# A change to a kernel

A Trainium2 kernel in Tile. Each change is traced through the code before it is run; then its result is given, and at the end why.

## The inputs

From the reference program:

~~~python
D_MODEL = 1024
BATCH = 1
SEQ = 1024
DEPTH = 1
N_META = 16
CONV_K = 4
RMS_EPS = 1e-6
L2_EPS = 1e-6
D_FF = 4 * D_MODEL
N_BRANCH = 3
GDN_HEADS = 8
GDN_DK = 128
GDN_DV = 128
GDN_CHUNK = 64
GDN_QK_W = GDN_HEADS * GDN_DK
GDN_V_W = GDN_HEADS * GDN_DV
SSD_HEADS = 16
SSD_HEAD_DIM = 64
SSD_INNER = SSD_HEADS * SSD_HEAD_DIM
SSD_GROUPS = 4
SSD_HPG = SSD_HEADS // SSD_GROUPS
SSD_STATE = 128
SSD_CHUNK = 128
SSD_CONV_DIM = SSD_INNER + 2 * SSD_GROUPS * SSD_STATE
SWA_Q_HEADS = 16
SWA_KV_HEADS = 4
SWA_REP = SWA_Q_HEADS // SWA_KV_HEADS
SWA_HEAD_DIM = 64
SWA_WINDOW = 128
SWA_Q_W = SWA_Q_HEADS * SWA_HEAD_DIM
SWA_KV_W = SWA_KV_HEADS * SWA_HEAD_DIM
IN_SIZES = (GDN_QK_W, GDN_QK_W, GDN_V_W, GDN_V_W, GDN_HEADS, GDN_HEADS,
            SSD_INNER, SSD_CONV_DIM, SSD_HEADS,
            SWA_Q_W, SWA_KV_W, SWA_KV_W,
            N_BRANCH * D_MODEL)
IN_W = sum(IN_SIZES)
kernel_name = "hybrid_gdn_ssd_swa_sink_block"
_first_inputs = setup_inputs
~~~

The reference program's inputs, by name, type and shape:

~~~text
x: float32 [1, 1024, 1024]
meta_tokens: float32 [16, 1024]
norm1_w: float32 [1, 1024]
w_in: float32 [1, 1024, 11808]
gdn_conv_w: float32 [1, 4, 3072]
gdn_a_log: float32 [1, 8]
gdn_dt_bias: float32 [1, 8]
gdn_norm_w: float32 [1, 128]
ssd_conv_w: float32 [1, 4, 2048]
ssd_conv_b: float32 [1, 2048]
ssd_dt_bias: float32 [1, 16]
ssd_a_log: float32 [1, 16]
ssd_d: float32 [1, 16]
ssd_norm_w: float32 [1, 1024]
swa_sinks: float32 [1, 16]
w_proj_gdn: float32 [1, 1024, 1024]
w_proj_ssd: float32 [1, 1024, 1024]
w_proj_swa: float32 [1, 1024, 1024]
w_out: float32 [1, 1024, 1024]
norm2_w: float32 [1, 1024]
w_up: float32 [1, 1024, 4096]
w_down: float32 [1, 4096, 1024]
final_norm_w: float32 [1024]
~~~

## The kernel

This version passes the check below. Parts that the changes do not touch are left out, as marked.

~~~python
from contextlib import ExitStack
import concourse.bass as bass
import concourse.tile as tile
from concourse import mybir
from concourse.masks import make_identity
F32 = mybir.dt.float32
F32R = mybir.dt.float32r
U32 = mybir.dt.uint32
AF = mybir.ActivationFunctionType
ALU = mybir.AluOpType
AX = mybir.AxisListType
PSUM = bass.MemoryType.PSUM
DRAM = bass.MemoryType.DRAM
P = 128
D = 1024
KT = D // P
SEQ = 1024
META = 16
T = SEQ + META
NB = SEQ // P
NC = NB + 1
GH = 8
SH = 16
SG = 4
NFF = 32
L2E = 1e-6
RMSE = 1e-6
CH_ALL = ((0, 348), (348, 346), (694, 346))
HALVES = ((0, 528), (528, T))
CH_REAL = ((META, 512), (META + 512, 512))
C_CONVG = 0
C_CONVS = C_CONVG + 96
C_CONVB = C_CONVS + 64
C_N1 = C_CONVB + 16
C_N2 = C_N1 + 8
C_GNW = C_N2 + 8
C_SNW = C_GNW + 1
C_DSK = C_SNW + 8
NCOL = C_DSK + 8
W_G = 0
W_S = 32
W_A = 56
W_M = 68
KW = SEQ + 4 * META
NM = 17
NPR = NFF // 2
HOIST = 2
WL, WR, WY, WS = 1800, 3200, 2000, 2200
def cs(c):
    return 0 if c == 0 else META + (c - 1) * P
class Trunk:
    def __init__(self, ctx, tc, I, out):
        self.ctx, self.tc, self.nc, self.I, self.out = ctx, tc, tc.nc, I, out
        nc = self.nc
        self.const = ctx.enter_context(tc.tile_pool(name="const", bufs=1))
        self.wst = ctx.enter_context(tc.tile_pool(name="wst", bufs=2))
        self.dram = ctx.enter_context(tc.tile_pool(name="scr", bufs=1, space=DRAM))
        self.pmm = ctx.enter_context(tc.tile_pool(name="pmm", bufs=3, space=PSUM))
        self.pcr = ctx.enter_context(tc.tile_pool(name="pcr", bufs=3, space=PSUM))
# ... lines 60 to 63 left out
        self.ident = const.tile([P, P], F32, name="ident")
        make_identity(nc, self.ident)
        self.tri = const.tile([P, P], F32, name="tri")
# ... lines 67 to 69 left out
        self.ones = const.tile([P, 1], F32, name="ones")
        nc.gpsimd.memset(self.ones, 1.0)
        self.pneg = const.tile([P, 16], F32, name="pneg")
        nc.gpsimd.memset(self.pneg, -0.5)
        self.ppos = const.tile([P, 16], F32, name="ppos")
        nc.gpsimd.memset(self.ppos, 0.5)
        self.cols = const.tile([P, NCOL], F32, name="cols")
        nc.scalar.dma_start(self.cols, I["cols"])
        self.hnw = const.tile([P, 9], F32, name="hnw")
        nc.vector.tensor_scalar(self.hnw, self.cols[:, C_GNW:C_GNW + 9], 0.5, None, op0=ALU.mult)
        self.hdk = const.tile([P, 8], F32, name="hdk")
        nc.vector.tensor_scalar(self.hdk, self.cols[:, C_DSK:C_DSK + 8], 0.5, None, op0=ALU.mult)
        self.sink = const.tile([P, SH], F32, name="sink")
        nc.scalar.dma_start(self.sink, I["sinks"].broadcast_to([P, SH]))
        self.yd = [self.dram.tile([KT, P, SEQ], F32, name=f"yd{b}") for b in range(3)]
        self.gad = self.dram.tile([3 * KT, P, SEQ], F32, name="gad")
        self.acd = self.dram.tile([NPR, 7, P, 512], F32, name="acd")
        self.hd = self.dram.tile([NB, P, D], F32, name="hd")
        self.rowd = self.dram.tile([32, NC, P], F32, name="rowd")
        self.ald = self.dram.tile([32, NC], F32, name="ald")
        self.frd = self.dram.tile([SG, NB, P], F32, name="frd")
    def open_psum(self):
        self.pbx.close()
        self.pbr = self.pbx.enter_context(self.tc.tile_pool(name="pbr", bufs=2, space=PSUM, reuse_waits="tile"))
    def pb(self, name):
        return self.pbr.tile([P, 512], F32, name=name, tag="pb", bufs=2)
    def pd(self, name):
        return self.pdr.tile([P, 512], F32, name=name, tag="pd", bufs=2)
    def pc(self, name):
        return self.pcr.tile([P, 512], F32, name=name, tag="pc", bufs=3)
    def split_w(self, src, name):
        nc = self.nc
        wr = self.wst.tile([P, KT, P], F32, name=name + "r", tag="wr")
        nc.sync.dma_start(wr.rearrange("p k c -> p (k c)"), src)
        wh = self.wst.tile([P, KT, P], F32R, name=name + "h", tag="wh")
        nc.scalar.activation(wh, wr, AF.Copy)
        wl = self.wst.tile([P, KT, P], F32R, name=name + "l", tag="wl")
        nc.gpsimd.tensor_tensor(wl, wr, wh.bitcast(F32), op=ALU.subtract)
        return wh, wl
    def half(self, tag, bufs, name, dt=F32R, pool=None):
        return (pool or self.lp).tile([P, 512], dt, name=name, tag=tag, bufs=bufs)
    def split_half(self, src, name, place, eng):
        nc = self.nc
        r = self.half("r", 4, name + "r", F32)
        nc.sync.dma_start(r, src)
        h, l = place(name + "h"), place(name + "l")
        nc.scalar.activation(h, r, AF.Copy)
        eng.tensor_tensor(l, r, h.bitcast(F32), op=ALU.subtract)
        return h, l
    def gemm(self, w, h, chunks, name, ptag="mm", bufs=3):
        nc = self.nc
        wh, wl = w
        hh, hl = h
        for c0, n in chunks:
            ps = self.pmm.tile([P, 512], F32, name=name, tag=ptag, bufs=3)
            seq = ((wh, hh), (wh, hl), (wl, hh))
            for i, (a, b) in enumerate(seq):
                for k in range(KT):
                    nc.tensor.matmul(ps[:, 0:n], a[:, k, :], b[k][:, c0:c0 + n],
# ... lines 129 to 131 left out
    def weave(self, steps):
        self.co, self.room = steps, 0
    def tick(self, n):
        if self.co is None:
            return
        self.room -= n
        if self.room <= 0:
            co, self.co = self.co, None
            w = next(co, None)
            if w is not None:
                self.co, self.room = co, w
    def drain(self):
        co, self.co = self.co, None
        if co is not None:
            for _ in co:
                pass
    def proj(self, t, chunks, name):
        w = self.split_w(self.I["win"][t], name)
        return self.gemm(w, (self.hnh, self.hnl), chunks, name)
    def stage_norm(self):
        nc, tc = self.nc, self.tc
        hnh = self.hn.tile([P, KT, T], F32R, name="hnh")
        hnl = self.hn.tile([P, KT, T], F32R, name="hnl")
# ... lines 155 to 157 left out
        n1b = xp.tile([P, D], F32, name="n1b", bufs=1)
        nc.scalar.dma_start(n1b, self.I["n1row"].broadcast_to([P, D]))
        ss = xp.tile([P, NC], F32, name="xss", bufs=1)
        nc.vector.memset(ss, 1.0)
        rs = xp.tile([P, NC], F32, name="xrs", bufs=1)
        xts = []
        for c in range(NC):
            n = META if c == 0 else P
            xt = xp.tile([P, D], F32, name="xt", bufs=NC)
# ... lines 167 to 169 left out
            sq = xp.tile([P, D], F32, name="xsq", bufs=1)
            nc.scalar.activation(sq[0:n], xt[0:n], AF.Square, accum_out=ss[0:n, c:c + 1])
        for c in range(NC):
# ... lines 173 to 179 left out
            xn = xp.tile([P, D], F32, name="xn", bufs=3)
# ... lines 181 to 195 left out
    def stage_small(self):
        nc, tc = self.nc, self.tc
        const = self.c2
        R = 32
        self.ngam = const.tile([P, NC, R], F32, name="ngam")
        self.eg = const.tile([P, NC, R], F32, name="eg")
        self.neg = const.tile([P, NC, GH], F32, name="neg")
        self.tail = const.tile([P, NC, R], F32, name="tail")
        self.egl = const.tile([P, R, NC], F32, name="egl")
        self.beta = const.tile([P, NC, GH], F32, name="beta")
        self.dt8 = const.tile([P, NC, SH], F32, name="dt8")
        sp = self.sp
        self.val = sp.tile([P, NC, R], F32, name="val")
        wr = sp.tile([P, KT, R], F32, name="wsr")
        nc.scalar.dma_start(wr.rearrange("p k c -> p (k c)"), self.I["wsm"])
        wh = sp.tile([P, KT, R], F32R, name="wsh")
        nc.vector.tensor_copy(wh, wr)
        wl = sp.tile([P, KT, R], F32R, name="wsl")
        nc.vector.tensor_tensor(wl, wr, wh.bitcast(F32), op=ALU.subtract)
        par = sp.tile([P, 3, R], F32, name="par")
        nc.scalar.dma_start(par.rearrange("p a r -> p (a r)"), self.I["par"].broadcast_to([P, 3 * R]))
        su = sp.tile([R, NC * P], F32, name="su", tag="su")
        for c0, n in CH_ALL:
            ps = self.pmm.tile([P, 512], F32, name="smm", tag="mm", bufs=3)
# ... lines 220 to 229 left out
        def t(name):
            return sp.tile(b3, F32, name=name)
# ... lines 232 to 243 left out
        s2 = t("s2")
        nc.vector.tensor_tensor(s2, s, s, op=ALU.mult)
# ... lines 246 to 253 left out
        fac = sp.tile([P, R], F32, name="fac")
# ... lines 255 to 266 left out
        rows = sp.tile([R, NC, P], F32, name="rows", tag="su")
        alr = sp.tile([R, NC], F32, name="alr")
# ... lines 269 to 281 left out
        alb = sp.tile([P, R, NC], F32, name="alb")
# ... lines 283 to 288 left out
    def bt(self, tag, name, shape=None):
        if tag in self.tags:
            return self.br.tile(shape or [P, T], F32, name=name, tag=tag, bufs=self.tags[tag])
        return self.bp.tile(shape or [P, T], F32, name=name, tag=tag, bufs=self.xtags[tag])
    def together(self, *gens):
        out = [None] * len(gens)
        live = list(range(len(gens)))
        while live:
            for i in list(live):
                try:
                    next(gens[i])
                except StopIteration as e:
                    out[i] = e.value
                    live.remove(i)
        return out
    def conv_silu(self, *args):
        return self.together(self.conv_steps(*args))[0]
    def conv_steps(self, wt, tag, wcol, bcol, name):
# ... lines 307 to 309 left out
        dst = self.bt(tag, name + "2")
        nc.gpsimd.memset(raw[:, 0:3], 0.0)
        for c0, n, ps in self.proj(wt, CH_ALL, name):
# ... lines 313 to 326 left out
        return dst
    def gate_silu(self, wt, dst, name):
        nc = self.nc
        for c0, n, ps in self.proj(wt, CH_REAL, name):
            th = self.bt("th", name + "th", [P, 528])[:, 0:512]
            nc.scalar.activation(th, ps, AF.Tanh, scale=0.5)
            nc.vector.scalar_tensor_tensor(dst[:, c0 - META:c0 - META + n], th, 1.0, ps,
                                           op0=ALU.add, op1=ALU.mult)
    def to_tok(self, src, name, nchunk=NC, pool=None):
        nc = self.nc
        for c0 in range(0, nchunk, 4):
            m = min(4, nchunk - c0)
            ps = (pool or self.pb)(name)
            for j in range(m):
                s = cs(c0 + j)
                nc.tensor.transpose(ps[:, j * P:(j + 1) * P], src[:, s:s + P], self.ident)
            yield c0, m, ps[:, 0:m * P].rearrange("p (c t) -> p c t", t=P)
    def rows_of(self, r, name):
        gm = self.bt("gm", name, [P, NC, P])
        self.nc.sync.dma_start(gm, self.rowd[r:r + 1].broadcast_to([P, NC, P]))
        return gm
    def gdn_in(self, h, i, tag, name):
        return self.conv_steps(W_G + 4 * h + i, tag, C_CONVG + 4 * (i * GH + h), None, name)
    def gdn_first(self):
        k2, v2 = self.together(self.gdn_in(0, 1, "k2", "k"), self.gdn_in(0, 2, "qv", "v"))
        return dict(h=0, k2=k2, v2=v2)
    def gdn_k(self, h):
        return dict(h=h, k2=self.together(self.gdn_in(h, 1, "k2", "k"))[0])
    def gdn_kr(self, st):
        nc, h, k2 = self.nc, st["h"], st["k2"]
        s = lambda nm, w=NC: self.sm.tile([P, w], F32, name=nm)
        pss = s("pss")
        kt = self.bt("kt", "kt", [P, NC, P])
        for c0, m, ps in self.to_tok(k2, "ktp"):
            nc.scalar.copy(kt[:, c0:c0 + m, :], ps)
            for c in range(c0, c0 + m):
                jk = self.sm.tile([P, P], F32, name="jk", bufs=1)
# ... lines 364 to 384 left out
        dm0 = self.sm.tile([32, 32], F32, name="dm0")
# ... lines 386 to 389 left out
        w0 = self.sm.tile([32, 32], F32, name="w0")
# ... lines 391 to 399 left out
        ps = self.pb("kk0")
# ... lines 401 to 404 left out
    def gdn_v(self, s):
        if "v2" not in s:
            s["v2"] = self.together(self.gdn_in(s["h"], 2, "qv", "v"))[0]
    def gdn_vr(self, s):
        nc, vsc, v2 = self.nc, s["vsc"], s["v2"]
        vt = self.bt("vt", "vt", [P, NC, P])
        for c0, m, ps in self.to_tok(v2, "vtp"):
            nc.vector.tensor_tensor(vt[:, c0:c0 + m, :], ps,
                                    vsc[:, c0:c0 + m].unsqueeze(2).broadcast_to([P, m, P]), op=ALU.mult)
        s["vt"] = vt
    def gdn_q(self, st):
        h = st["h"]
        st["q2"] = self.together(self.gdn_in(h, 0, "qv", "q"))[0]
    def gdn_qr(self, st):
        nc, q2, qt, k2, dm, bk = self.nc, st["q2"], st["qt"], st["k2"], st["dm"], st["bk"]
        s = lambda nm, w=NC: self.sm.tile([P, w], F32, name=nm)
# ... lines 421 to 432 left out
        for c0 in (1, 5):
# ... lines 434 to 437 left out
            for j in range(4):
                c = c0 + j
                jk = self.sm.tile([P, P], F32, name="jk", bufs=1)
# ... lines 441 to 444 left out
    def gdn_solve(self, s):
# ... lines 446 to 448 left out
        lbd = self.dram.tile([n_, 32, 32], F32, name="lbd", bufs=2)
        ubd = self.dram.tile([n_, 33, 32], F32, name="ubd", bufs=2)
# ... lines 451 to 469 left out
        tt = self.tt
        um = self.sm.tile([32, 32], F32, name="um")
# ... lines 472 to 480 left out
    def gdn_levels(self, s):
        nc = self.nc
        w, u, tt = s["w"], s["u"], self.tt
        def v(ps, lo, hi, t):
            return ps[lo:hi, 0:NB * t].rearrange("p (c t) -> p c t", t=t)
        q = self.bt("qs", "qs", [P, NB, 64])
        ps = self.pc("lq")
# ... lines 488 to 494 left out
        ps = self.pc("lu")
# ... lines 496 to 502 left out
        ps = self.pc("lt")
# ... lines 504 to 508 left out
        ps = self.pc("lq2")
# ... lines 510 to 515 left out
        ps = self.pc("lu2")
# ... lines 517 to 521 left out
    def gdn_scan(self, s):
        nc = self.nc
        h, vt, kt, u = s["h"], s["vt"], s["kt"], s["u"]
        S = None
        ms = self.sm.tile([P, NB], F32, name="ms")
        for c in range(NC):
# ... lines 528 to 531 left out
            else:
                ps = self.pc("ks")
                nc.tensor.matmul(ps[:, 0:P], s["k2"][:, cs(c):cs(c) + P], S, start=True, stop=True)
                rr = self.sm.tile([P, P], F32, name="rr")
# ... lines 536 to 542 left out
            y = self.sm.tile([P, P], F32, name="y")
# ... lines 544 to 546 left out
            if c < NC - 1:
                ps = self.pc("psn")
                nc.tensor.matmul(ps[:, 0:P], kt[0:n, c, :], y[0:n], start=True, stop=True)
                S2 = self.sm.tile([P, P], F32, name="S")
# ... lines 551 to 555 left out
                S = S2
            if c > 0:
# ... lines 558 to 561 left out
                sqo = self.sm.tile([P, P], F32, name="sqo", bufs=1)
# ... lines 563 to 565 left out
    def gdn_gate(self, s):
        s["g"] = self.bt("gt", "gt", [P, SEQ])
        self.gate_silu(W_G + 4 * s["h"] + 3, s["g"], "gg")
    def gdn_final(self, s):
        nc = self.nc
        h, vt, ms = s["h"], s["vt"], s["ms"]
        f0 = self.sm.tile([P, NB], F32, name="f0")
        nc.vector.scalar_tensor_tensor(f0, ms, 1.0 / P, s["qe"], op0=ALU.mult, op1=ALU.add)
        f = self.sm.tile([P, NB], F32, name="f")
# ... lines 575 to 608 left out
    def gdn_tail(self, s):
        yield from self.gdn_levels(s)
        yield from self.gdn_scan(s)
# ... lines 612 to 624 left out
    def ssd_b(self, st):
        g = st["g"]
        st["b2"] = self.conv_silu(W_S + 6 * g + 2, "qv", C_CONVS + 4 * (8 + g), C_CONVB + 8 + g, "b")
    def ssd_c(self, st):
        g = st["g"]
        st["c2"] = self.conv_silu(W_S + 6 * g + 3, "k2", C_CONVS + 4 * (12 + g), C_CONVB + 12 + g, "c")
    def ssd_bt(self, st):
        nc = self.nc
        btk = st["btk"] = self.bt("gm", "btk", [P, NC, P])
        for c0, m, ps in self.to_tok(st["b2"], "btp"):
            nc.scalar.copy(btk[:, c0:c0 + m, :], ps)
    def ssd_cb(self, st):
        nc, b2, c2 = self.nc, st["b2"], st["c2"]
        cb = st["cb"] = self.bt("qt", "cb", [P, NB, P])
        for c0 in (1, 5):
            ps = self.pb("cb")
            for j in range(4):
                a = cs(c0 + j)
                nc.tensor.matmul(ps[:, j * P:(j + 1) * P], b2[:, a:a + P], c2[:, a:a + P], start=True, stop=True)
            nc.scalar.copy(cb[:, c0 - 1:c0 + 3, :], ps.rearrange("p (c t) -> p c t", t=P))
    def ssd_x(self, st, t):
        g = st["g"]
        x2 = self.conv_silu(W_S + 6 * g + t, "kt", C_CONVS + 4 * (2 * g + t), C_CONVB + 2 * g + t, "x")
        st.setdefault("xs", []).append(x2)
# ... lines 649 to 652 left out
        for c0, m, ps in self.to_tok(st["xs"][t], "xtp"):
# ... lines 654 to 663 left out
    def ssd_z(self, st, t):
        z = self.bt("x4", "z", [P, SEQ])
        self.gate_silu(W_S + 6 * st["g"] + 4 + t, z, "z")
        st.setdefault("z", []).append(z)
# ... lines 668 to 704 left out
        nc, dms, xd, yt = self.nc, st["dms", t], st["xd"], st["yts"][t]
# ... lines 706 to 716 left out
    def ssd_feat(self, st, t):
        nc, g, x2, yt = self.nc, st["g"], st["xs"][t], st["yts"][t]
        for c0 in (1, 5):
            ps = self.pc("yfs")
            for j in range(4):
                nc.tensor.transpose(ps[:, j * P:(j + 1) * P], yt[:, c0 - 1 + j, :], self.ident)
            sl = x2[:, cs(c0):cs(c0) + 512]
            nc.vector.scalar_tensor_tensor(sl, sl, self.hdk[:, 2 * g + t:2 * g + t + 1], ps,
                                           op0=ALU.mult, op1=ALU.add)
        nc.gpsimd.tensor_tensor(x2[:, META:T], x2[:, META:T], st["z"][t], op=ALU.mult)
    def ssd_stats(self, st):
# ... lines 728 to 738 left out
        f1 = self.sm.tile([P, NB], F32, name="sf1")
        nc.vector.tensor_scalar(f1, sts[:, 0:NB], 1.0 / 1024.0, RMSE, op0=ALU.mult, op1=ALU.add)
        f = st["f"] = self.sm.tile([P, NB], F32, name="sf")
        nc.gpsimd.tensor_tensor(f, f1, self.pneg[:, 0:NB], op=ALU.pow)
    def ssd_row(self, st):
        nc, g = self.nc, st["g"]
        ps = self.pc("sfr")
        nc.tensor.transpose(ps[0:NB, 0:P], st["f"], self.ident)
        fr = self.sm.tile([NB, P], F32, name="sfr")
        nc.vector.tensor_copy(fr, ps[0:NB, 0:P])
        nc.sync.dma_start(self.frd[g], fr)
    def ssd_norm(self, st):
        nc, g = self.nc, st["g"]
        fb = self.bt("gt", "fb", [P, SEQ])
        nc.sync.dma_start(fb, self.frd[g].rearrange("c t -> (c t)").unsqueeze(0).broadcast_to([P, SEQ]))
        for t in range(2):
            x2 = st["xs"][t]
            nc.vector.scalar_tensor_tensor(x2[:, META:T], x2[:, META:T],
                                           self.hnw[:, 1 + 2 * g + t:2 + 2 * g + t], fb,
                                           op0=ALU.mult, op1=ALU.mult)
            nc.sync.dma_start(self.yd[1][2 * g + t], x2[:, META:T])
    def open_rest(self):
        self.px.close()
        self.px = ExitStack()
        self.bp = self.px.enter_context(self.tc.tile_pool(name="bp2", bufs=1, reuse_waits="tile"))
        nc = self.nc
        self.trim = self.bp.tile([P, P], U32, name="trim")
        trt = self.bt("hs", "trt", [P, P])
        nc.gpsimd.memset(trt, 1.0)
        nc.gpsimd.affine_select(out=trt, in_=trt, compare_op=ALU.is_ge, fill=0.0,
                                base=0, pattern=[[-1, P]], channel_multiplier=1)
        nc.vector.tensor_copy(self.trim, trt)
# ... lines 771 to 803 left out
    def swa_pair(self, pr, last):
# ... lines 805 to 807 left out
        for c0, n, ps in self.proj(wt, CH_ALL, "ak"):
            nc.scalar.copy(kf[:, c0:c0 + n], ps)
        ks = [self.br.tile([P, KW], F32R, name="ks0", tag="k2", bufs=self.tags["k2"]),
              self.br.tile([P, KW], F32R, name="ks1", tag="kt", bufs=self.tags["kt"])]
        kls = [self.br.tile([P, KW], F32R, name="kl0", tag="gm", bufs=self.tags["gm"]),
               self.br.tile([P, KW], F32R, name="kl1", tag="kt", bufs=self.tags["kt"])]
        def cat(t, rows):
            return [t[rows, 0:P], t[rows, P + META:P + META + 816].rearrange("p (g w) -> p g w", w=272)[:, :, 0:256],
                    t[rows, KW - P:KW], t[rows, P:KW].rearrange("p (g w) -> p g w", w=KW - P)[:, :, 0:META]]
# ... lines 817 to 839 left out
        for c0, n, ps in self.proj(wt + 1, CH_ALL, "av"):
            nc.scalar.copy(vf[:, c0:c0 + n], ps)
        vt = self.bt("vt", "vta", [P, NC, P])
        for c0, m, ps in self.to_tok(vf, "vap", NC, self.pc):
# ... lines 844 to 848 left out
        for r in range(4):
            qs = [self.br.tile([P, SEQ], F32R, name="qa", tag="qt", bufs=self.tags["qt"]),
                  self.bp.tile([P, SEQ], F32R, name="qb", tag="x4", bufs=self.xtags["x4"])]
            for c0, n, ps in self.proj(wt + 2 + r, CH_REAL, "aq"):
                ql = self.br.tile([P, 528], F32R, name="ql", tag="th", bufs=self.tags["th"])[:, 0:512]
# ... lines 854 to 862 left out
            def scores(n):
# ... lines 864 to 868 left out
                psc = self.pbr.tile([P, 2, 512], F32, name="sc", tag="ps2", bufs=1)
# ... lines 870 to 881 left out
                s2 = lambda nm: self.sm.tile([P, 2], F32, name=nm)
# ... lines 883 to 948 left out
    def stage_swa(self):
        pmc = self.bt("gt", "pmc", [P, 4, P])
        self.nc.gpsimd.memset(pmc, 0.0)
        self.pmc = [pmc[:, i, :] for i in range(4)]
        self.swa_pair(0, False)
        return self.swa_pair(1, True)
    def gate_w(self, b, m):
        return self.split_w(self.I["win"][W_M + KT * b + m], "mg")
    def merge_gates(self, b, ms, w=None):
        nc = self.nc
        for m in ms:
            for c0, n, ps in self.gemm(w or self.gate_w(b, m), (self.hnh, self.hnl), CH_REAL, "mgm"):
                t = self.tp.tile([P, 512], F32, name="gt", tag="t", bufs=4)
                nc.scalar.activation(t, ps, AF.Tanh, scale=0.5)
                self.gates[m, (c0 - META) // 512] = t
    def merge_load(self, b):
        place = lambda n: self.half("y", 4 * KT, n)
        self.y = [[self.split_half(self.yd[b][k][:, 512 * c:512 * c + 512], "y", place, self.nc.vector)
                   for c in range(2)] for k in range(KT)]
    def merge_proj(self, b, m):
        nc = self.nc
        wh, wl = self.split_w(self.I["wpr"][b, m], "wp")
        acc = [p("pr") for p in (self.pd, self.pc)]
# ... lines 972 to 977 left out
        for c, ps in enumerate(acc):
# ... lines 979 to 983 left out
            else:
                mg = self.mg[m, c]
                nc.vector.scalar_tensor_tensor(t, t, 1.0, ps, op0=ALU.add, op1=ALU.mult)
                nc.vector.tensor_tensor(mg, mg, t, op=ALU.add)
    def stage_merge(self, w2):
        self.mg = {}
        seq = [(b, m) for b in range(3) for m in range(KT)]
        for i, (b, m) in enumerate(seq):
            if m == 0:
                self.merge_load(b)
            if i < len(seq) - 2:
                self.merge_gates(seq[i + 2][0], (seq[i + 2][1],), w2 if i == 0 else None)
            self.merge_proj(b, m)
    def stage_out(self):
        nc = self.nc
        self.h2, mh, ml = [], {}, {}
        self.ur, self.uo = {}, {}
# ... lines 1001 to 1009 left out
        mm = lambda n: self.pmm.tile([P, 512], F32, name=n, tag="mm", bufs=3)
        for th in range(2):
            for q in range(2):
                acc = [(4 * th + i, p("pso")) for i, p in enumerate((mm, self.pc, self.pd, mm))]
                for k in range(KT):
                    place = ((lambda n: self.half("t", 4, n, pool=self.tp)) if k % 2 else
                             (lambda n: self.wst.tile([P, 512], F32R, name=n, tag="wh" if n[-1] == "h" else "wl")))
# ... lines 1017 to 1029 left out
    def row_scale(self, t):
        nc = self.nc
        s2 = self.lp.tile([P, 2], F32, name="ss2", tag="ss", bufs=4)
        for i in range(2):
            sq = self.half("t", 4, "sqm", F32, self.tp)
            nc.scalar.activation(sq, self.h2[t][:, 512 * i:512 * i + 512], AF.Square, accum_out=s2[:, i:i + 1])
        ss = self.lp.tile([P, 1], F32, name="ssm", tag="ss1", bufs=4)
        nc.vector.tensor_tensor(ss, s2[:, 0:1], s2[:, 1:2], op=ALU.add)
        nc.vector.tensor_scalar(ss, ss, 1.0 / D, RMSE, op0=ALU.mult, op1=ALU.add)
        return ss
    def h2tile(self, name, shape=(P, D), dt=F32):
        return self.rp.tile(list(shape), dt, name=name, tag="h2", bufs=NB)
    def y2(self, name, dt=F32):
        return self.half("y", 4 * KT, name, dt)
    def m2(self, name, dt=F32):
        return self.half("m", NM, name, dt)
    def d2(self, name, dt=F32):
        return self.half("d", 2 * KT, name, dt, self.rp)
    def t2(self, name, dt=F32):
        return self.half("t", 4, name, dt, self.tp)
    def r2(self, name, dt=F32):
        return self.half("r", 4, name, dt)
    def split(self, src, hi, lo, eng=None):
        nc = self.nc
        nc.scalar.activation(hi, src, AF.Copy)
        (eng or nc.vector).tensor_tensor(lo, src, hi.bitcast(F32), op=ALU.subtract)
        return hi, lo
    def u_prep(self, c):
        nc = self.nc
        self.hs = {}
        for t in range(4 * c, 4 * c + 4):
            nc.sync.dma_start(self.hd[t], self.h2[t])
            r = self.final_stats(t)
            if c:
                w = self.h2tile("hs")
                hs = [w[:, 0:512], w[:, 512:D]]
            else:
                hs = [self.y2("hs") for _ in range(2)]
            for i in range(2):
                nc.vector.tensor_scalar(hs[i], self.h2[t][:, 512 * i:512 * i + 512], r[:, 0:1], None, op0=ALU.mult)
            self.hs[t % 4] = hs
    def u_tile(self, c, k):
        nc = self.nc
        ps = self.pc("ups")
        for t in range(4):
            nc.tensor.transpose(ps[:, t * P:(t + 1) * P],
                                self.hs[t][k // 4][:, (k % 4) * P:(k % 4 + 1) * P], self.ident)
        n2 = self.cols[:, C_N2 + k:C_N2 + k + 1]
        u = self.ur[c, k] = self.y2("u") if c == 0 else (self.t2 if k < 4 else self.r2)("u")
        nc.scalar.activation(u, ps, AF.Copy, scale=n2)
        if c == 0:
            self.uo[0 if k < 4 else 1, k % 4] = self.split(u, self.y2("uh", F32R), self.y2("ul", F32R))
    def u_mix(self):
        nc = self.nc
        b11, b12, b21, b22 = ([self.ur[c, 4 * i + k] for k in range(4)] for i in range(2) for c in range(2))
        t2 = []
        for k in range(4):
            nc.vector.tensor_tensor(b11[k], b12[k], b11[k], op=ALU.subtract)
        for k in range(4):
            nc.vector.tensor_tensor(b12[k], b22[k], b12[k], op=ALU.subtract)
        for k in range(4):
            self.uo[2, k] = self.split(b22[k], self.y2("uh", F32R), self.y2("ul", F32R))
            nc.vector.tensor_tensor(b22[k], b22[k], b11[k], op=ALU.subtract)
            self.uo[5, k] = self.split(b22[k], self.m2("uh", F32R), self.d2("ul", F32R))
        for k in range(4):
            self.uo[4, k] = self.split(b11[k], self.m2("uh", F32R), self.d2("ul", F32R))
        for k in range(4):
            self.uo[6, k] = self.split(b12[k], self.m2("uh", F32R), self.d2("ul", F32R))
        for k in range(4):
            nc.vector.tensor_tensor(b21[k], b21[k], b22[k], op=ALU.subtract)
            self.uo[3, k] = self.split(b21[k], self.m2("uh", F32R), self.d2("ul", F32R))
    def up_mm(self, ps, w, p):
        wh, wl = w
        ops = [self.uo[p, k] for k in range(4)]
        for j, (x, y) in enumerate(((wh, 0), (wh, 1), (wl, 0))):
            for k in range(4):
                self.nc.tensor.matmul(ps, x[:, k * P:(k + 1) * P], ops[k][y], start=(j == 0 and k == 0),
                                      stop=(j == 2 and k == 3))
    def up_w1(self, j):
        w1 = self.wst.tile([P, D], F32, name="wu1", tag="wr")
        self.nc.sync.dma_start(w1, self.I["wup"][2 * j])
        return w1
    def up_first(self, w1):
        h, l = self.split(w1, self.wst.tile([P, D], F32R, name="wuh", tag="wh"),
                          self.wst.tile([P, D], F32R, name="wul", tag="wl"))
        return (h[:, 0:512], l[:, 0:512]), (h[:, 512:D], l[:, 512:D])
    def relu2(self, dst, src):
        self.nc.scalar.activation(dst, src, AF.Relu)
        self.nc.scalar.activation(dst, dst, AF.Square)
    def keep(self, j, i, src):
        self.nc.sync.dma_start(self.acd[j, i], src)
    def up_hoist(self, j):
        pa = self.pd("up1")
        a11, a12 = self.up_first(self.up_w1(j))
        self.up_mm(pa, a11, 0)
        pb = self.pmm.tile([P, 512], F32, name="up2", tag="mm", bufs=3)
        self.up_mm(pb, a12, 1)
        return pa, pb
    def up_pair(self, j, pre):
        nc = self.nc
        tt = nc.vector.tensor_tensor
        w1 = self.up_w1(j)
        w2 = self.h2tile("wu2")
        nc.sync.dma_start(w2, self.I["wup"][2 * j + 1])
        a = [w1[:, 0:512], w1[:, 512:D], w2[:, 0:512], w2[:, 512:D]]
        bank = (lambda n: self.pmm.tile([P, 512], F32, name=n, tag="mm", bufs=3))
        if pre is None:
            a11, a12 = self.up_first(w1)
            pa = self.pd("up1")
            self.up_mm(pa, a11, 0)
        else:
            pa, pb = pre
        x1 = self.t2("x1")
        nc.scalar.copy(x1, pa)
        ss = self.h2tile("ss")
        tt(ss[:, 0:512], a[2], a[3], op=ALU.add)
        tt(ss[:, 512:D], ss[:, 0:512], a[0], op=ALU.subtract)
        h, l = self.split(ss, self.h2tile("sh", dt=F32R), self.h2tile("sl", dt=F32R))
        s1, s2 = (h[:, 0:512], l[:, 0:512]), (h[:, 512:D], l[:, 512:D])
        if pre is None:
            pb = bank("up2")
            self.up_mm(pb, a12, 1)
        c11 = self.y2("c11")
        tt(c11, x1, pb, op=ALU.add)
        self.relu2(c11, c11)
        self.keep(j, 0, c11)
        p6 = bank("up6")
        self.up_mm(p6, s2, 5)
        u2 = self.t2("u2")
        tt(u2, x1, p6, op=ALU.add)
        p5 = self.pc("up5")
        self.up_mm(p5, s1, 4)
        u4 = self.t2("u4")
        tt(u4, u2, p5, op=ALU.add)
        st = self.h2tile("st")
        tt(st[:, 0:512], a[0], a[2], op=ALU.subtract)
        tt(st[:, 512:D], a[1], ss[:, 512:D], op=ALU.subtract)
        h, l = self.split(st, self.h2tile("sh", dt=F32R), self.h2tile("sl", dt=F32R))
        s3, s4 = (h[:, 0:512], l[:, 0:512]), (h[:, 512:D], l[:, 512:D])
        p7 = bank("up7")
        self.up_mm(p7, s3, 6)
        tt(u2, u2, p7, op=ALU.add)
        c22 = self.y2("c22")
        tt(c22, u2, p5, op=ALU.add)
        self.relu2(c22, c22)
        self.keep(j, 2, c22)
        p3 = self.pc("up3")
        self.up_mm(p3, s4, 2)
        c12 = self.y2("c12")
        tt(c12, u4, p3, op=ALU.add)
        self.relu2(c12, c12)
        s = self.y2("s3")
        tt(s, c11, c12, op=ALU.subtract)
        self.keep(j, 5, s)
        s = self.y2("s1")
        tt(s, c12, c22, op=ALU.add)
        self.keep(j, 3, s)
        sq = self.y2("s2")
        tt(sq, s, c11, op=ALU.subtract)
        self.keep(j, 4, sq)
        a22 = self.split(a[3], self.r2("wh", F32R), self.r2("wl", F32R))
        p4 = self.pc("up4")
        self.up_mm(p4, a22, 3)
        c21 = self.y2("c21")
        tt(c21, u2, p4, op=ALU.add)
        self.relu2(c21, c21)
        self.keep(j, 1, c21)
        s = self.y2("s4")
        tt(s, c21, sq, op=ALU.subtract)
        self.keep(j, 6, s)
    def stage_up(self):
        self.u_prep(1)
        pre = [self.up_hoist(0)]
        for k in range(4):
            self.u_tile(1, k)
            self.u_tile(1, k + 4)
        pre += [self.up_hoist(j) for j in range(1, HOIST)]
        self.u_mix()
        for j in range(NPR):
            self.up_pair(j, pre[j] if j < HOIST else None)
    def stage_down(self):
        nc = self.nc
        tt = nc.vector.tensor_tensor
        V = [self.d2("V") for _ in range(4)]
        E7 = [self.d2("E7") for _ in range(4)]
        for t in range(NB):
            self.h2[t] = self.h2tile(f"h3{t}")
# ... lines 1217 to 1219 left out
        mm = lambda n: self.pmm.tile([P, 512], F32, name=n, tag="mm", bufs=3)
        flip = 0
        nw = 0
        for p0, n in ((0, 6), (6, 5), (11, 5)):
            first, lastc = p0 == 0, p0 + n == NPR
            prs = range(p0, p0 + n)
            b1, b21, b22 = [], [], []
            for j in prs:
                w = self.wst.tile([P, D], F32, name="wd1", tag=("wr", "wh", "wl")[nw % 3])
                nw += 1
                nc.sync.dma_start(w, self.I["wdn"][2 * j])
                b1.append(w)
            for j in prs:
                for i, b in enumerate((b21, b22)):
                    w = self.m2("wd2")
                    nc.sync.dma_start(w, self.I["wdn"][2 * j + 1][:, 512 * i:512 * i + 512])
                    b.append(w)
            b11, b12 = [w[:, 0:512] for w in b1], [w[:, 512:D] for w in b1]
            T1 = [self.y2("T1") for _ in prs]
            def product(acc, ai, bs, mix=None, tail=False, eng=None):
                ops = []
                for i, j in enumerate(prs):
                    if mix:
                        mix(i)
                    r = (self.t2 if i % 2 else self.r2)("ar")
                    nc.sync.dma_start(r, self.acd[j, ai])
                    ah, al = self.split(r, self.y2("ah", F32R), self.y2("al", F32R))
                    wh, wl = self.split(bs[i], self.y2("wh", F32R), self.y2("wl", F32R), eng)
                    ops.append((ah, al, wh, wl))
                def mms(i, t):
                    ah, al, wh, wl = ops[i]
                    for m, (x, y) in enumerate(((ah, wh), (ah, wl), (al, wh))):
                        nc.tensor.matmul(acc[t], x[:, t * P:(t + 1) * P], y,
                                         start=(i == 0 and m == 0), stop=(i == n - 1 and m == 2))
                if tail:
                    for t in range(4):
                        for i in range(n):
                            mms(i, t)
                else:
                    for i in range(n):
                        for t in range(4):
                            mms(i, t)
            def accum(acc, *dst, fresh=False):
                for t in range(4):
                    for d in dst:
                        if fresh:
                            nc.scalar.copy(d[t], acc[t])
                        else:
                            tt(d[t], d[t], acc[t], op=ALU.add)
            def bank():
                nonlocal flip
                flip ^= 1
                return [mm("dn"), mm("dn"), mm("dn"), self.pd("dn")] if flip else                     [self.pc("dn"), self.pc("dn"), self.pc("dn"), self.pd("dn")]
            ps = bank()
            product(ps, 0, b11, eng=nc.gpsimd)
            accum(ps, V, fresh=first)
            accum(ps, C11)
            ps = bank()
            product(ps, 3, T1, mix=lambda i: tt(T1[i], b12[i], b11[i], op=ALU.subtract))
            accum(ps, C12, C22)
            ps = bank()
            product(ps, 1, b21, eng=nc.gpsimd)
            accum(ps, C11)
            ps = bank()
            product(ps, 6, b22, eng=nc.gpsimd)
            accum(ps, C12)
            ps = bank()
            product(ps, 4, T1, mix=lambda i: tt(T1[i], b22[i], T1[i], op=ALU.subtract))
            accum(ps, V)
            if lastc:
                for t in range(4):
                    tt(C12[t], C12[t], V[t], op=ALU.add)
            ps = bank()
            product(ps, 5, b22, mix=lambda i: tt(b22[i], b22[i], b12[i], op=ALU.subtract))
            accum(ps, E7, fresh=first)
            if lastc:
                fb = [self.d2("fnb") for _ in range(2)]
                for i in range(2):
                    nc.scalar.dma_start(fb[i], self.I["fnrow"][:, 512 * i:512 * i + 512].broadcast_to([P, 512]))
                for t in range(4):
# ... lines 1300 to 1302 left out
                for t in range(4):
                    self.final_apply(t, self.final_stats(t), fb)
            ps = bank()
            product(ps, 2, b21, mix=lambda i: tt(b21[i], b21[i], T1[i], op=ALU.subtract), tail=lastc)
            if not lastc:
                accum(ps, C21)
            else:
                for t in range(4):
                    tt(C21[t], C21[t], ps[t], op=ALU.add)
                    self.final_apply(4 + t, self.final_stats(4 + t), fb)
    def stage_mlp(self):
        self.stage_up()
        self.stage_down()
    def final_stats(self, t):
        ss = self.row_scale(t)
        r = self.lp.tile([P, 1], F32, name="rsf", tag="rsf", bufs=4)
        self.nc.gpsimd.tensor_tensor(r, ss, self.pneg[:, 0:1], op=ALU.pow)
        return r
    def final_apply(self, t, r, fb):
        nc = self.nc
        for i in range(2):
            h = self.h2[t][:, 512 * i:512 * i + 512]
            nc.vector.scalar_tensor_tensor(h, h, r[:, 0:1], fb[i], op0=ALU.mult, op1=ALU.mult)
            nc.sync.dma_start(self.out[t * P:(t + 1) * P, 512 * i:512 * i + 512], h)
    def open_branches(self):
        nc, tc = self.nc, self.tc
        self.br = self.pa.enter_context(tc.tile_pool(name="br", bufs=1, reuse_waits="tile"))
        self.tags = dict(raw=2, th=3, qv=1, gm=1, k2=2, kt=3, vt=2, dm=2, w=2, gt=1, qt=2)
        self.xtags = dict(lb=1, ub=1, xt=1, qs=1, x4=2, hs=3, vb=2)
    def open_gdn(self):
        nc, tc = self.nc, self.tc
        self.sm = self.pa.enter_context(tc.tile_pool(name="sm", bufs=2, reuse_waits="tile"))
        bp = self.bp = self.px.enter_context(tc.tile_pool(name="bp", bufs=1))
        self.tt = bp.tile([P, NB, 64], F32, name="tt")
        nc.vector.memset(self.tt, 0.0)
        n_ = 4 * NB + 1
        self.eye3 = bp.tile([3 * n_, 11, 32], F32, name="eye3")
        eyd = self.dram.tile([33, 32], F32, name="eyd")
# ... lines 1341 to 1344 left out
def build(ctx, tc, I, out):
    k = Trunk(ctx, tc, I, out)
    nc = tc.nc
    pool = lambda st, name, **kw: st.enter_context(tc.tile_pool(name=name, **{"bufs": 1, **kw}))
    ph, ps, px = ExitStack(), ExitStack(), ExitStack()
    k.px = ExitStack()
    k.pa = ExitStack()
# ... lines 1352 to 1371 left out
        w2 = k.gate_w(0, 2)
# ... lines 1373 to 1377 left out
        k.lp = pool(ctx, "lp", reuse_waits="tile")
# ... lines 1379 to 1384 left out
def layout(x, meta_tokens, norm1_w, w_in, gdn_conv_w, gdn_a_log, gdn_dt_bias, gdn_norm_w,
# ... lines 1386 to 1388 left out
    A = lambda a: np.asarray(a)
# ... lines 1390 to 1415 left out
    def tiles(m):
        kk, n = m.shape
        return c(m.reshape(kk // P, P, n // P, P).transpose(2, 1, 0, 3).reshape(n // P, P, kk))
# ... lines 1419 to 1438 left out
def kernel(**inputs):
    import concourse.bacc as bacc
    from concourse.bass_utils import run_bass_kernel_spmd
    nc = bacc.Bacc("TRN2", target_bir_lowering=False, num_devices=1)
    arrays = layout(**inputs)
    I = {k: nc.dram_tensor(f"in_{k}", v.shape, F32, kind="ExternalInput").ap() for k, v in arrays.items()}
    out = nc.dram_tensor("out", (SEQ, D), F32, kind="ExternalOutput").ap()
    with tile.TileContext(nc) as tc, ExitStack() as ctx:
        build(ctx, tc, I, out)
    r = run_bass_kernel_spmd(nc, [{f"in_{k}": v for k, v in arrays.items()}], core_ids=[0])
    return r.results[0]["out"].reshape(1, SEQ, D)
~~~

## The check

Each version is built for the chip and then run in the instruction-level simulator with its race detector on. The run must end, and the outputs must be finite and agree with the reference within bounds. A version can fail by a data race, a semaphore race, a deadlock, NaN or inf, wrong values, a read of memory that it has not written, or a refusal by the build. The simulator fills memory that was never written with NaN and refuses most reads of bytes that still belong to an earlier tile. Tile gives a tile its slot at its first write; tiles of one tag take their slots in the order in which the code first writes them, while other ready work may be reordered; a deadlock over slots is found when the kernel is built. The race detector takes semaphore waits and drains, with what follows from them, as order. Queue order serves between TensorE's matmuls and transposes, except in the row-tile case below; on another engine it does not order a compute instruction's write after an earlier compute instruction's read, whatever the distance. It also counts as data races, when nothing orders them, two engines on one PSUM bank and 32-partition quadrant, reads included; two matmuls from different row tiles of one tiling mode into one bank and quadrant; and two Pool instructions in which different Q7 cores both read or both write the same 16 partitions, the cores being counted from each operand's start partition. A wait on an engine's compute instruction covers its earlier compute instructions. Most reads of SBUF or PSUM bytes last written under another tensor's name are refused, padding included.

## Change 1, to the kernel above

~~~diff
--- before.py
+++ after.py
@@ -44,7 +44,7 @@
 KW = SEQ + 4 * META
 NM = 17
 NPR = NFF // 2
-HOIST = 2
+HOIST = 5
 WL, WR, WY, WS = 1800, 3200, 2000, 2200
 def cs(c):
     return 0 if c == 0 else META + (c - 1) * P
@@ -84,6 +84,7 @@
         self.yd = [self.dram.tile([KT, P, SEQ], F32, name=f"yd{b}") for b in range(3)]
         self.gad = self.dram.tile([3 * KT, P, SEQ], F32, name="gad")
         self.acd = self.dram.tile([NPR, 7, P, 512], F32, name="acd")
+        self.xd = self.dram.tile([HOIST, P, 512], F32, name="xd")
         self.hd = self.dram.tile([NB, P, D], F32, name="hd")
         self.rowd = self.dram.tile([32, NC, P], F32, name="rowd")
         self.ald = self.dram.tile([32, NC], F32, name="ald")
@@ -1082,22 +1083,24 @@
     def u_mix(self):
         nc = self.nc
         b11, b12, b21, b22 = ([self.ur[c, 4 * i + k] for k in range(4)] for i in range(2) for c in range(2))
-        t2 = []
-        for k in range(4):
-            nc.vector.tensor_tensor(b11[k], b12[k], b11[k], op=ALU.subtract)
-        for k in range(4):
-            nc.vector.tensor_tensor(b12[k], b22[k], b12[k], op=ALU.subtract)
-        for k in range(4):
-            self.uo[2, k] = self.split(b22[k], self.y2("uh", F32R), self.y2("ul", F32R))
-            nc.vector.tensor_tensor(b22[k], b22[k], b11[k], op=ALU.subtract)
-            self.uo[5, k] = self.split(b22[k], self.m2("uh", F32R), self.d2("ul", F32R))
-        for k in range(4):
-            self.uo[4, k] = self.split(b11[k], self.m2("uh", F32R), self.d2("ul", F32R))
-        for k in range(4):
-            self.uo[6, k] = self.split(b12[k], self.m2("uh", F32R), self.d2("ul", F32R))
-        for k in range(4):
-            nc.vector.tensor_tensor(b21[k], b21[k], b22[k], op=ALU.subtract)
-            self.uo[3, k] = self.split(b21[k], self.m2("uh", F32R), self.d2("ul", F32R))
+        def sub(dst, x, y):
+            for k in range(4):
+                nc.vector.tensor_tensor(dst[k], x[k], y[k], op=ALU.subtract)
+        def ops(p, x, hi, lo):
+            for k in range(4):
+                self.uo[p, k] = self.split(x[k], hi("uh", F32R), lo("ul", F32R))
+        sub(b11, b12, b11)
+        ops(4, b11, self.m2, self.d2)
+        yield
+        sub(b11, b22, b11)
+        ops(5, b11, self.m2, self.d2)
+        yield
+        sub(b12, b22, b12)
+        ops(6, b12, self.m2, self.d2)
+        yield
+        ops(2, b22, self.y2, self.y2)
+        sub(b21, b21, b11)
+        ops(3, b21, self.m2, self.d2)
     def up_mm(self, ps, w, p):
         wh, wl = w
         ops = [self.uo[p, k] for k in range(4)]
@@ -1124,41 +1127,53 @@
         self.up_mm(pa, a11, 0)
         pb = self.pmm.tile([P, 512], F32, name="up2", tag="mm", bufs=3)
         self.up_mm(pb, a12, 1)
-        return pa, pb
-    def up_pair(self, j, pre):
-        nc = self.nc
-        tt = nc.vector.tensor_tensor
+        x1 = self.m2("x1")
+        self.nc.scalar.copy(x1, pa)
+        self.nc.sync.dma_start(self.xd[j], x1)
+        c11 = self.m2("c11")
+        self.nc.vector.tensor_tensor(c11, x1, pb, op=ALU.add)
+        self.relu2(c11, c11)
+        self.keep(j, 0, c11)
+    def up_ss(self, j):
+        tt = self.nc.vector.tensor_tensor
         w1 = self.up_w1(j)
         w2 = self.h2tile("wu2")
-        nc.sync.dma_start(w2, self.I["wup"][2 * j + 1])
+        self.nc.sync.dma_start(w2, self.I["wup"][2 * j + 1])
         a = [w1[:, 0:512], w1[:, 512:D], w2[:, 0:512], w2[:, 512:D]]
-        bank = (lambda n: self.pmm.tile([P, 512], F32, name=n, tag="mm", bufs=3))
-        if pre is None:
-            a11, a12 = self.up_first(w1)
-            pa = self.pd("up1")
-            self.up_mm(pa, a11, 0)
-        else:
-            pa, pb = pre
-        x1 = self.t2("x1")
-        nc.scalar.copy(x1, pa)
         ss = self.h2tile("ss")
         tt(ss[:, 0:512], a[2], a[3], op=ALU.add)
         tt(ss[:, 512:D], ss[:, 0:512], a[0], op=ALU.subtract)
         h, l = self.split(ss, self.h2tile("sh", dt=F32R), self.h2tile("sl", dt=F32R))
-        s1, s2 = (h[:, 0:512], l[:, 0:512]), (h[:, 512:D], l[:, 512:D])
-        if pre is None:
+        return a, w1, ss, (h[:, 0:512], l[:, 0:512]), (h[:, 512:D], l[:, 512:D])
+    def up_pair(self, j, pre=None):
+        nc = self.nc
+        tt = nc.vector.tensor_tensor
+        bank = (lambda n: self.pmm.tile([P, 512], F32, name=n, tag="mm", bufs=3))
+        x1 = self.t2("x1")
+        c11 = self.y2("c11")
+        if j < HOIST:
+            a, w1, ss, s1, s2 = pre or self.up_ss(j)
+            nc.sync.dma_start(x1, self.xd[j])
+            nc.sync.dma_start(c11, self.acd[j, 0])
+        else:
+            a, w1, ss, s1, s2 = self.up_ss(j)
+            a11, a12 = self.up_first(w1)
+            pa = self.pd("up1")
+            self.up_mm(pa, a11, 0)
+            nc.scalar.copy(x1, pa)
             pb = bank("up2")
             self.up_mm(pb, a12, 1)
-        c11 = self.y2("c11")
-        tt(c11, x1, pb, op=ALU.add)
-        self.relu2(c11, c11)
-        self.keep(j, 0, c11)
+            tt(c11, x1, pb, op=ALU.add)
+            self.relu2(c11, c11)
+            self.keep(j, 0, c11)
+            if j == NPR - 1:
+                self.down_head()
+        p5 = self.pc("up5")
+        self.up_mm(p5, s1, 4)
         p6 = bank("up6")
         self.up_mm(p6, s2, 5)
         u2 = self.t2("u2")
         tt(u2, x1, p6, op=ALU.add)
-        p5 = self.pc("up5")
-        self.up_mm(p5, s1, 4)
         u4 = self.t2("u4")
         tt(u4, u2, p5, op=ALU.add)
         st = self.h2tile("st")
@@ -1199,14 +1214,28 @@
         self.keep(j, 6, s)
     def stage_up(self):
         self.u_prep(1)
-        pre = [self.up_hoist(0)]
+        self.up_hoist(0)
         for k in range(4):
             self.u_tile(1, k)
             self.u_tile(1, k + 4)
-        pre += [self.up_hoist(j) for j in range(1, HOIST)]
-        self.u_mix()
-        for j in range(NPR):
-            self.up_pair(j, pre[j] if j < HOIST else None)
+        self.up_hoist(1)
+        pre = None
+        for j, _ in enumerate(self.u_mix()):
+            if j == 0:
+                pre = self.up_ss(0)
+            self.up_hoist(2 + j)
+        self.up_pair(0, pre)
+        for j in range(1, NPR):
+            self.up_pair(j)
+    def down_head(self):
+        self.w1s, self.a1s = [], []
+        for i in range(6):
+            w = self.wst.tile([P, D], F32, name="wd1", tag=("wr", "wh", "wl")[i % 3])
+            self.nc.gpsimd.dma_start(w, self.I["wdn"][2 * i])
+            self.w1s.append(w)
+            r = self.m2("ar")
+            self.nc.gpsimd.dma_start(r, self.acd[i, 0])
+            self.a1s.append(r)
     def stage_down(self):
         nc = self.nc
         tt = nc.vector.tensor_tensor
@@ -1224,11 +1253,14 @@
             first, lastc = p0 == 0, p0 + n == NPR
             prs = range(p0, p0 + n)
             b1, b21, b22 = [], [], []
-            for j in prs:
-                w = self.wst.tile([P, D], F32, name="wd1", tag=("wr", "wh", "wl")[nw % 3])
-                nw += 1
-                nc.sync.dma_start(w, self.I["wdn"][2 * j])
-                b1.append(w)
+            if first:
+                b1 = self.w1s
+            else:
+                for j in prs:
+                    w = self.wst.tile([P, D], F32, name="wd1", tag=("wr", "wh", "wl")[nw % 3])
+                    nw += 1
+                    nc.sync.dma_start(w, self.I["wdn"][2 * j])
+                    b1.append(w)
             for j in prs:
                 for i, b in enumerate((b21, b22)):
                     w = self.m2("wd2")
@@ -1236,16 +1268,23 @@
                     b.append(w)
             b11, b12 = [w[:, 0:512] for w in b1], [w[:, 512:D] for w in b1]
             T1 = [self.y2("T1") for _ in prs]
-            def product(acc, ai, bs, mix=None, tail=False, eng=None):
+            def prep(ai, bs, mix=None, eng=None):
                 ops = []
                 for i, j in enumerate(prs):
                     if mix:
                         mix(i)
-                    r = (self.t2 if i % 2 else self.r2)("ar")
-                    nc.sync.dma_start(r, self.acd[j, ai])
+                    if first and ai == 0:
+                        r = self.a1s[i]
+                    else:
+                        r = (self.t2 if i % 2 else self.r2)("ar")
+                        nc.sync.dma_start(r, self.acd[j, ai])
                     ah, al = self.split(r, self.y2("ah", F32R), self.y2("al", F32R))
                     wh, wl = self.split(bs[i], self.y2("wh", F32R), self.y2("wl", F32R), eng)
                     ops.append((ah, al, wh, wl))
+                return ops
+            def product(acc, *args, **kw):
+                run(acc, prep(*args, **kw))
+            def run(acc, ops, tail=False):
                 def mms(i, t):
                     ah, al, wh, wl = ops[i]
                     for m, (x, y) in enumerate(((ah, wh), (ah, wl), (al, wh))):
@@ -1296,6 +1335,7 @@
                 fb = [self.d2("fnb") for _ in range(2)]
                 for i in range(2):
                     nc.scalar.dma_start(fb[i], self.I["fnrow"][:, 512 * i:512 * i + 512].broadcast_to([P, 512]))
+                ops = prep(2, b21, mix=lambda i: tt(b21[i], b21[i], T1[i], op=ALU.subtract))
                 for t in range(4):
                     tt(E7[t], E7[t], V[t], op=ALU.add)
                     tt(C21[t], C21[t], E7[t], op=ALU.add)
@@ -1303,10 +1343,11 @@
                 for t in range(4):
                     self.final_apply(t, self.final_stats(t), fb)
             ps = bank()
-            product(ps, 2, b21, mix=lambda i: tt(b21[i], b21[i], T1[i], op=ALU.subtract), tail=lastc)
             if not lastc:
+                product(ps, 2, b21, mix=lambda i: tt(b21[i], b21[i], T1[i], op=ALU.subtract))
                 accum(ps, C21)
             else:
+                run(ps, ops, tail=True)
                 for t in range(4):
                     tt(C21[t], C21[t], ps[t], op=ALU.add)
                     self.final_apply(4 + t, self.final_stats(4 + t), fb)
~~~

### Trace

Step 1. Hunks in order.
- `HOIST` goes from 2 to 5.
- New DRAM tile `xd` [5, P, 512].
- `u_mix` becomes a generator with three yields. It touches tags m, d and y.
- `up_hoist` now evacuates its banks through two m tiles, to `xd[j]` and `acd[j, 0]`.
- `up_ss` is split out (tags wr and h2). `up_pair` reloads x1 (tag t) and c11 (tag y) for j < 5, and p5 now precedes p6.
- `stage_up` interleaves hoists with `u_mix`. `down_head` at j = 15 loads six `wd1` (wr, wh, wl) and six `ar` (m) from the Pool queue.
- `stage_down` takes `w1s` and `a1s` for the first group. `product` is split into `prep` and `run`, and the last prep moves ahead of the E7 and final work.

Step 2. Algebra of `u_mix`. The comprehension runs i outside c, so b11=ur[0,k], b12=ur[1,k], b21=ur[0,4+k], b22=ur[1,4+k]. Old operands: uo4 = b12-b11, uo6 = b22-b12, uo2 = b22, uo5 = b22-(b12-b11), uo3 = b21-uo5. New: `sub(b11, b12, b11)` gives uo4. `sub(b11, b22, b11)` gives b22-(b12-b11), which is uo5. `sub(b12, b22, b12)` gives uo6, with b12 still original because only b11 was overwritten. uo2 takes the untouched b22, and `sub(b21, b21, b11)` gives uo3. All five agree, down to operand order. Overwriting b11 after its split is a tracked write-after-read.

Step 3. Does the generator run to its end? There are three yields, so j = 0, 1, 2 and hoists 2, 3, 4. The fourth `next` runs the ops(2) and ops(3) part, then the loop ends. With hoists 0 and 1 before it, `xd[0..4]` and `acd[0..4, 0]` are all written before `up_pair(0)`. `xd` has exactly five entries. Hoists need only uo[0] and uo[1], which are set in `u_tile(0, k)`; its calls are in left-out lines, but the old hoist 0 stood at the same point.

Step 4. Tag m, 17 slots. Hoists 0 and 1 use two transient tiles each. ops(4) keeps 4, hoist 2 adds 2 transient, ops(5) makes 8 kept, hoist 3 gives 10 at most, ops(6) makes 12, hoist 4 gives 14, ops(3) makes 16 kept. x1 is freed by the add and its DMA, c11 by its keep; x1 needs only its own hoist's c11, which the add writes, and c11 needs no later m tile. Everything fits.

Step 5. Tag wr has 2 slots, and `up_ss(0)` holds one until `up_pair(0)` computes st. Can hoists 2, 3 and 4 proceed? Each w1 dies at its split, so the other slot serves them in turn, if slots come from what is free rather than strict rotation. The printed code settles that: y keeps 24 operand tiles through 16 pairs while 8 others cycle, which rotation could not support. The free list serves.

Step 6. Tag h2, 8 slots. `up_ss(0)` takes wu2, ss, sh, sl; the four `hs` tiles die with `u_tile(1, ...)`, which precedes, and h2[4..7] die in `u_prep(1)`. Pair 0 adds st, sh, sl, for 7. Pair 1 starts with the eighth and waits on releases owned by pair 0. No cycle.

Step 7. Tags y and t. Before pair 0, y holds uo0 and uo1 (16), b11 and b21 (8) and uo2 (8): 32 of 32. b11 and b21 die at the last splits, so c11 can be loaded. t holds b12 (4), dead after ops(6), so x1 gets a slot. Per pair t needs x1, u2, u4: three of four.

Step 8. Reload correctness. x1 is filled by a DMA from `xd[j]`, c11 from `acd[j, 0]` after relu2. The later reads `tt(s, c11, c12)` and `tt(sq, s, c11)` want the post-relu2 value, which is what was kept. The Trainium skill says two DMAs on one queue are unordered without the completion semaphore; both DRAM tensors are tracked tiles, so the read waits for the store.

Step 9. PSUM. Hoists use pd (2) and mm (3), freed by the copy and add now inside `up_hoist`; formerly two stayed open. In the pair, p5 is pc and p6 mm, both opened by start=True. p5 is read by u4 and c22, before p4, and pc has three slots. No conflict arises: each tile is a whole bank and the reads are on tracked tiles.

Step 10. `down_head` at pair 15. m has 16 operands live and one free slot. Pool issues w0, ar0, w1, then ar1 must wait for an operand of uo[4]. Is that release behind something on Pool? The remaining pair 15 code uses PE, ScalarE, VectorE and sync only: `self.split(...)` without eng means vector, keep is sync. It asks for no m, wr, wh or wl tile. So uo[4] dies after p5, uo[5] after p6, and the ar loads proceed. The second wr load waits for pair 15's w1, last read in st; that too is independent of Pool. The waiting is one-directional.

Step 11. The first group in `stage_down`. m needs six ar plus twelve wd2, 18 against 17. The twelfth wd2 waits on a1s[0], which the splits of `prep(0, b11)` release. Those splits need only w1s, a1s and y slots; y's operands are freed by the end of pair 15. No wd2 is read in product 0, and sync loads queued behind the blocked one (acd with ai=3) serve product 3 only. The wait ends.

Step 12. wst rotation. Six w1s use wr, wh, wl twice, filling 2 slots each. `nw` now starts at 0 for group two, where it was 6; 6 % 3 = 0, so the tags match. Indices `2 * i` and acd[i, 0] for i 0..5 match prs of the first group. Pool's DMAs are F32 to F32 in SBUF, legal without cast.

Step 13. Last prep. `b21[i] - T1[i]` reads T1 after the ai=4 mix; product 5's mix changes only b22. y: T1 5, product 5's 20, then 20 more, against 32; the excess waits on product 5's matmuls, already written before. ar tiles in t are freed by splits before sqm asks. fb adds 2 d tiles to V and E7, 10 of 16. `run(ps, ops, tail=True)` keeps the old order, n and acc. Non-last groups call `product` without tail, default False.

Step 14. Weighing. No data mismatch, unwritten read or slot cycle was found. The riskiest access is the m tile of ar1 in `down_head`, requested while 16 operands are live; it is closed by `self.up_mm(p5, s1, 4)`, which follows and needs nothing from Pool or tag m. The left-out lines of stage_out remain a small uncertainty. The forecast is that the version passes.

Verdict before the run: it passes the check (chance of passing: 83 in 100).

### Result

The version passed the check. It also gave the right result on a Trainium2 chip.

## Why change 1 passed

A near version deadlocked:

~~~text
DeadlockException: Deadlock detected!
Tile ar_21101 (needed by I-21102, InstDMACopy from kernel.py::1237) is waiting for a slot of tag 'm' of pool 'lp' (bufs=17); all of that tag's slots are held by ar_21097, uh_18723, uh_18727, uh_18731, uh_18735, uh_18794, uh_18798, uh_18802, uh_18806, uh_18854, uh_18858, uh_18862, uh_18866, uh_18930, uh_18934, uh_18938, uh_18942.
Tile wu1_21121 (needed by I-21122, InstDMACopy from kernel.py::1113) is waiting for a slot of tag 'wr' of pool 'wst' (bufs=2); all of that tag's slots are held by wd1_21095, wd1_21107.
[cut]
~~~

From that version to this one:

~~~diff
--- before.py
+++ after.py
@@ -1167,4 +1167,6 @@
             self.relu2(c11, c11)
             self.keep(j, 0, c11)
+            if j == NPR - 1:
+                self.down_head()
         p5 = self.pc("up5")
         self.up_mm(p5, s1, 4)
@@ -1224,8 +1226,6 @@
             self.up_hoist(2 + j)
         self.up_pair(0, pre)
-        for j in range(1, NPR - 1):
+        for j in range(1, NPR):
             self.up_pair(j)
-        self.down_head()
-        self.up_pair(NPR - 1)
     def down_head(self):
         self.w1s, self.a1s = [], []
~~~

The deciding rule is in the check's account of Tile: tiles of one tag are first written in code order. It follows that a wait over a slot must not depend on a later tile of that tag. Tag `wr` has two slots, and `down_head` asks for two of them (i = 0 and 3).

In the near version `self.down_head()` stood before `self.up_pair(NPR - 1)`. The message shows `wr` held by wd1_21095 and wd1_21107 while wu1_21121, pair 15's first weight tile, waits. Those `wd1` tiles are last read in `stage_down`, down to product 5's `b12`. Its splits need `y` tiles ordered after pair 15's `c11`, and `c11` needs wu1. Meanwhile ar_21101 waits on 16 `uh` operands plus ar_21097, 17 of 17, and pair 15 is the last reader of those operands.

In this version the call sits in `up_pair` under `if j == NPR - 1:`, after `a, w1, ss, s1, s2 = self.up_ss(j)` and `self.up_first(w1)`. Pair 15 already owns its `wr`, `wh` and `wl` tiles, and the rest of it requests none of those tags and no `m` tile. The second `wr` load waits only for `w1`, last read in `st`. The `ar` loads still wait for operands, but pair 15 can finish and release them. The chip run was also right.

The trace in hindsight. The forecast was right. Step 10 decided it: "It asks for no m, wr, wh or wl tile", with `w1` last read in `st`. Its 16 operands plus one `ar` match the message's 17 holders. One detail in step 7 is false: "b11 and b21 die at the last splits"; b11's last read is `sub(b21, b21, b11)`, and only b21 dies at a split. The total of 32 stands. Step 14 ranks the `m` wait as riskiest and closes it with `self.up_mm(p5, s1, 4)`; that line runs only because pair 15 already holds its `wr` tile, which step 10 had established. Step 3 rested on left-out calls of `u_tile(0, k)`. The pass settles that doubt and the slot waits of steps 4 to 7, 11 and 13 in the build.

To carry over. When loads for a later stage are hoisted ahead of the current stage's end, check for every tag they fill that the current stage has already first-written its last tile of that tag, or that the hoisted tiles leave it a slot without needing that stage to finish.
